# A change to a kernel

A Trainium2 kernel in raw Bass. Each change is traced through the code before it is run; then its result is given, and at the end why.

## The inputs

From the reference program:

~~~python
D_MODEL = 1024
BATCH = 1
SEQ = 256
DEPTH = 1
HEAD_DIM = 64
DILATED_GROUPS = ((128, 1), (512, 4), (2048, 16))
N_DIL = len(DILATED_GROUPS)
HEADS_PER_GROUP = 8
N_ATTN_HEADS = N_DIL * HEADS_PER_GROUP
ATTN_WIDTH = N_ATTN_HEADS * HEAD_DIM
ATTN_OUT_WIDTH = HEADS_PER_GROUP * HEAD_DIM
ATTN_BLOCK = 128
N_REL_BUCKETS = 32
REL_MAX_DISTANCE = 2048
D_INNER = 2 * D_MODEL
SSM_HEAD_DIM = 64
N_SSM_HEADS = D_INNER // SSM_HEAD_DIM
N_SSM_GROUPS = 4
HEADS_PER_SSM_GROUP = N_SSM_HEADS // N_SSM_GROUPS
D_STATE = 128
CONV_WIDTH = 4
SSD_CHUNK = 128
XBC_WIDTH = D_INNER + 2 * N_SSM_GROUPS * D_STATE
N_BRANCHES = 2
D_FF = -(-8 * D_MODEL // (3 * 256)) * 256
IN_PROJ_WIDTH = 3 * ATTN_WIDTH + D_INNER + XBC_WIDTH + N_SSM_HEADS + N_BRANCHES * D_MODEL
EPS = 1e-6
DEPTH_2 = 4
GRID_W = 64
CTX_LEN = 256
N_MIXERS = 3
D_FF_2 = 4 * D_MODEL
GLA_HEADS = 4
GLA_KEY_DIM = D_MODEL // 2
GLA_VAL_DIM = D_MODEL
GLA_DK = GLA_KEY_DIM // GLA_HEADS
GLA_DV = GLA_VAL_DIM // GLA_HEADS
def setup_inputs(seed=0):
    out = dict(first_inputs(seed))
    for name, value in second_inputs(seed + 1).items():
        if name != "x":
            out[name + "_2"] = value
    return out
def setup_inputs(seed=0):
    import zlib
    import numpy as np
    out = dict(_drawn_inputs(seed))
    spreads = {}
    factors = {'norm1_w': 2.782,
     'conv_b': 3.427,
     'ssm_norm_w': 4.72,
     'norm2_w': 3.795,
     'g_norm_mix_2': 5.091,
     'g_norm_mlp_2': 3.401,
     'gla_b_g_2': 4.261,
     'gla_g_head_2': 8.0,
     'conv_b_pw1_2': 43.289,
     'conv_b_dw_2': 37.326,
     'conv_ln_g_2': 43.538,
     'conv_ln_b_2': 178.795,
     'conv_b_pw2_2': 64.0,
     'attn_g_q_2': 28.379,
     'attn_g_k_2': 25.991,
     'd_skip': 2.9}
    for name, (base, spread) in spreads.items():
        noise = np.random.default_rng([zlib.crc32(name.encode()), seed]).standard_normal(out[name].shape)
        drawn = base * np.exp(spread * noise) if base else spread * noise
        out[name] = __import__('jax').numpy.asarray(drawn.astype(out[name].dtype))
    for name, factor in factors.items():
        out[name] = (out[name] * factor).astype(out[name].dtype)
    return out
~~~

## The kernel

This version passes the check below. Parts that the changes do not touch are left out, as marked.

~~~python
from contextlib import ExitStack
import numpy as np
import concourse.bass as bass
from concourse import mybir
F32 = mybir.dt.float32
F32R = mybir.dt.float32r
ALU = mybir.AluOpType
ACT = mybir.ActivationFunctionType
AX = mybir.AxisListType
P = 128
D = 1024
KC = D // P
S = 256
T2 = 2 * S
# ... lines 15 to 17 left out
RAW = 4
SPL = 2
MODU = 24
GAPM = 6
HD = 64
GROUP_HEADS = 8
DILATIONS = (1, 4, 16)
NG = len(DILATIONS)
BUCKETS = 32
# ... lines 27 to 29 left out
DI = 2 * D
SSM_HEADS = DI // HD
SSM_G = 4
NST = 128
XBC = DI + 2 * SSM_G * NST
FF = 2816
FC = FF // P
XC = XBC // P
LAYERS = 4
FF2 = 4 * D
GH = 4
DV = 256
GCH = 64
# ... lines 43 to 48 left out
    at, n = {}, 0
    for name, w in items:
        at[name] = (n, w)
        n += w
    return at, n
VEC, NVEC = layout([
# ... lines 55 to 59 left out
CST, NCST = layout([("ident", P), ("ones", P), ("tri", P), ("blocks", P), ("causal", GCH), ("anticausal", GCH),
# ... lines 61 to 88 left out
    rel = np.zeros((BUCKETS, 384 + NG * 384), np.float32)
# ... lines 90 to 107 left out
class Role:
    def __init__(self, eng, sems):
        self.eng, self.sems, self.n = eng, sems, {}
    def value(self, key):
        return self.n.get(key, 0)
    def next(self, name, k=1, key=None):
        key = key or "w " + name
        self.n[key] = self.n.get(key, 0) + k
        return self.sems[name], self.value(key)
    def made(self, name, k=1):
        self.n["m " + name] = self.n.get("m " + name, 0) + k
        return self.sems[name], k
    def answered(self, made, taken):
        return self.sems[taken], self.value("m " + made)
    def own(self, name):
        return self.sems[name], self.value("m " + name)
SEMS = (["raw_loaded%d" % i for i in range(RAW)] + [
    "first_loaded", "params_loaded", "tables_loaded", "x_loaded", "ctx_loaded", "first_summed", "rel_table", "rel_stored", "rel_loaded0", "rel_loaded1", "wg2_loaded",
    "rope_loaded", "result_ready", "stored",
# ... lines 127 to 133 stand in the diff
    "spread_ready", "gap_ready", "decay_ready", "spread_exp", "mix_ready", "y_ready", "y_taken",
    "zg_ready", "z_ready", "zlog_ready", "cum_ready", "expb_ready", "gaps_ready", "kd_exp", "kd_ready",
# ... lines 136 to 139 left out
def unit_plan():
    u = []
    def run(what, n):
        u.extend((what, k) for k in range(n))
# ... lines 144 to 153 stand in the diff
    for p, n in enumerate((8, 8, 6)):
        run(("ffn_in", p), n)
# ... lines 156 to 174 left out
    ring = []
# ... lines 176 to 190 left out
def mod_beside(what, k):
# ... lines 192 to 195 left out
    if isinstance(what, tuple) and isinstance(what[0], tuple) and what[0][1] < LAYERS - 1 and what[1] < 2:
        (kind, layer), p = what
        n = 8 * p + (4 if kind == "mlp_out" else 0) + k
# ... lines 199 to 204 stand in the diff
    split = [p for p, (what, k) in enumerate(ring) if not is_mod(what)]
    plain = [p for p, (what, k) in enumerate(ring) if is_mod(what)]
    at = {}
# ... lines 208 to 214 left out
def place(nc, ctx):
    b = Buffers()
    def sb(stack, name, shape, dt=F32):
        return stack.enter_context(nc.sbuf_tensor(name, shape, dt))
    b.vec = sb(ctx, "vec", [P, NVEC])
    b.cst = sb(ctx, "cst", [P, NCST])
    b.raw = [sb(ctx, f"raw{i}", [P, KC, UC]) for i in range(RAW)]
    b.whi = [sb(ctx, f"whi{i}", [P, KC, UC], F32R) for i in range(SPL)]
    b.wlo = [sb(ctx, f"wlo{i}", [P, KC, UC], F32R) for i in range(SPL)]
    b.x = sb(ctx, "x", [P, KC, T2])
    b.part = [sb(ctx, f"part{i}", [P, T2]) for i in range(4)]
    b.rstd = sb(ctx, "rstd", [P, T2])
    b.cond = sb(ctx, "cond", [P, KC, 32])
    b.modrow = sb(ctx, "modrow", [P, UC])
    b.mod = [sb(ctx, f"mod{i}", [P, 2 * MODC]) for i in range(2)]
    b.modg = [sb(ctx, f"modg{i}", [P, 2 * KC * 2]) for i in range(2)]
    b.sg = [sb(ctx, f"sg{i}", [P, T2]) for i in range(2)]
# ... lines 232 to 251 stand in the diff
            b.xdt = sb(st, "xdt", [P, 2, DI])
            b.dt = sb(st, "dt", [P, 8, 2, SSM_HEADS])
# ... lines 254 to 259 left out
            b.big = [sb(st, f"big{n}", [P, DI // P, S], F32R) for n in ("hi", "lo")]
            b.ssm_out = sb(st, "ssm_branch_out", [P, KC, S])
    b.xn = [sb(ctx, f"xn{n}", [P, KC, T2], F32R) for n in ("hi", "lo")]
    with ExitStack() as st:
        b.hid = [sb(st, f"hid{n}", [P, KC, T2], F32R) for n in ("hi", "lo")]
# ... lines 265 to 282 left out
    with ExitStack() as st:
# ... lines 284 to 287 left out
        b.pt = [[sb(st, f"pt{i}{j}", [P, 4, P]) for j in range(2)] for i in range(2)]
# ... lines 289 to 294 stand in the diff
    return b.gqk[:, GH + h, :].rearrange("p (a t) -> p a t", t=P) if d else b.kdt0[h % 2][:]
# ... lines 296 to 300 left out
PAIR_STEPS = [(j, qt) for j in range(QH // 2) for qt in (0, 2, 1, 3)]
SCORE_BANKS, TURNED_BANKS, VALUE_BANKS = ((0, 1), (6, 7)), (4, 5), (2, 3)
def loads(nc, b, dram, R, sp):
# ... lines 304 to 306 left out
    sp.dma_start(b.cst[:, o:o + w], dram["cst"][:, o:o + w]).then_inc(R.sems["first_loaded"], 16)
    sp.dma_start(b.vec[:, 0:KC], dram["vec"][:, 0:KC]).then_inc(R.sems["first_loaded"], 16)
    wall, ring = dram["wall"], dram["ring"]
    split, plain, at = places(ring)
    for pos in range(len(ring)):
        if pos >= RAW:
            before = pos - RAW
            if is_mod(ring[before][0]):
                sp.wait_ge(R.sems["mod_rows"], plain.index(before) + 1)
            else:
                sp.wait_ge(R.sems["lo_ready"], split.index(before) + 1)
        sp.dma_start(b.raw[pos % RAW][:].rearrange("p k n -> p (k n)"), wall[pos]) \
            .then_inc(R.sems[f"raw_loaded{pos % RAW}"], 16)
        if pos == 1:
            sp.dma_start(b.vec[:, KC:NVEC], dram["vec"][:, KC:NVEC]).then_inc(R.sems["params_loaded"], 16)
            sp.dma_start(b.cst[:, 0:o], dram["cst"][:, 0:o]).then_inc(R.sems["params_loaded"], 16)
            sp.dma_start(b.cst[:, o + w:NCST], dram["cst"][:, o + w:NCST]).then_inc(R.sems["params_loaded"], 16)
# ... lines 324 to 329 stand in the diff
    sp.wait_ge(R.sems["stored"], 16)
def products(nc, b, R, pe, ring):
    mm = nc.tensor.matmul
    g = {"chunks": 0, "unit": 0, "norms": 0, "mods": 0}
    split, plain, at = places(ring)
    bank = b.bank
    cst = lambda name: b.cst[:, CST[name][0]:CST[name][0] + CST[name][1]]
    ident, ones, tri = cst("ident"), cst("ones"), cst("tri")
    def three(out, w, x, first, last):
        (wh, wl), (xh, xl) = w, x
        mm(out, wh, xh, start=first, stop=False)
        mm(out, wh, xl, start=False, stop=False)
        return mm(out, wl, xh, start=False, stop=last)
    def unit(x, t, kc=KC, k0=0, tokens_out=False, fresh=False, single=False,
# ... lines 344 to 346 left out
        for c in range(1 if single else 2):
# ... lines 348 to 357 left out
            else:
                tiles = t // P // 2
# ... lines 360 to 374 left out
            pe.wait_ge(R.sems["chunk_taken"], g["chunks"] - 1)
# ... lines 376 to 384 left out
    def mods(layer, n, bank_of_sums, first):
        for _ in range(n):
            m = g["mods"]
            pos = plain[m]
# ... lines 389 to 401 left out
    def mod_sums(m, layer, bank_of_sums, first):
        pe.wait_ge(R.sems["mod_rows_taken"], m + 1)
        for c in range(2):
            o = UC + 4 * (m - MODU * layer - first) + 2 * c
            last = mm(bank_of_sums[:, o:o + 2], b.modrow[:, c * P:(c + 1) * P], cst("strips"), start=True, stop=True)
        last.then_inc(*R.made("mod_ready"))
    def stage(n, x, t, fresh=False, beside=None, between=None, **kw):
        for k in range(n):
            what, number = ring[split[g["unit"]]]
            unit(x, t, fresh=fresh and k == 0, between=between and (lambda: between(k)), **kw)
            if beside:
# ... lines 413 to 421 stand in the diff
        g["norms"] += 1
# ... lines 423 to 425 left out
        mm(bank[4][:, 0:t], ones, b.part[(n - 1) % 2][:, 0:t], start=False, stop=True).then_inc(*R.made("sum_ready"))
# ... lines 427 to 432 left out
    stage(6, b.xn1, S, fresh=True)
# ... lines 434 to 436 left out
    for gr in range(NG):
        last = mm(bank[(4, 6, 7)[gr]][0:GROUP_HEADS, 0:384], b.relb[:, gr * GROUP_HEADS:(gr + 1) * GROUP_HEADS],
                  b.rel[:, 0:384], start=True, stop=True)
# ... lines 440 to 501 stand in the diff
        mm(bank[6][:, ct * 64:ct * 64 + 32], tri, b.dt[:, 2, ct, :], start=True, stop=True)
# ... lines 503 to 509 stand in the diff
    for gr in range(SSM_G):
# ... lines 511 to 513 left out
    pe.wait_ge(*R.next("state_taken", SSM_G))
    spread = [5, 6]
    def spread_sums(n):
        ct, quad = n // 8, n % 8
# ... lines 518 to 526 left out
    for ct in range(2):
# ... lines 528 to 535 stand in the diff
            n = ct * 8 + quad
            if quad < 7:
                spread_sums(n + 1)
            pe.wait_ge(*R.next("mix_ready"))
            if n >= 2:
                pe.wait_ge(*R.next("y_taken"))
            for h in range(4):
# ... lines 543 to 546 left out
                if ct:
                    last = mm(out, b.state1[:, head // 8, (head % 8) * HD:(head % 8 + 1) * HD],
# ... lines 549 to 555 stand in the diff
    stage(4, b.big, S, k0=KC, fresh=True)
    stage(8, b.xn1, S)
    stage(4, b.big, S, fresh=True)
    norm_sum(S)
    for p, n in enumerate((8, 8, 6)):
        stage(n, b.xn1, S, fresh=(p == 0))
        stage(4, b.big, S, kc=n, fresh=True)
# ... lines 563 to 587 left out
        def turn(h, c, tiles, out):
            for tt in tiles:
                last = nc.tensor.transpose(out[:, tt * P:(tt + 1) * P], b.go[:, tt, c * P:(c + 1) * P], ident)
            last.then_inc(*R.made("ot_ready"))
# ... lines 592 to 598 left out
        stage(1, b.xn, T2, fresh=True, single=True)
        pe.wait_ge(R.sems["chunk_taken"], 2 * at[("gla_qk", i // 3)])
        stage(4, b.xn, T2, beside=first_gates)
        stage(4, b.xn, T2, tokens_out=True, beside=first_weights)
        for _ in slow_unit(b.xn, t):
            pass
        pe.wait_ge(R.sems["chunk_taken"], 2 * at[("gla_r", i // 3)])
# ... lines 606 to 663 left out
        pe.wait_ge(R.sems["chunk_taken"], 2 * at[("gla_out", i // 3)])
        stage(4, b.xn, t, fresh=True)
    def conv():
        def depthwise(k):
            pe.wait_ge(R.sems["chunk_taken"], 2 * (at["pw1"] + k + 1))
# ... lines 669 to 689 left out
        stage(8, b.xn, T2, fresh=True, between=join_before, beside=depthwise_before)
# ... lines 691 to 697 left out
        stage(4, b.xn, T2, fresh=True)
# ... lines 699 to 730 left out
        def turn(n):
            tiles = 4 if PAIR_STEPS[n][1] < 2 else 2
            for odd in range(2):
                pe.wait_ge(*R.next("diag_ready"))
                if n:
                    pe.wait_ge(*R.next("turned_taken"))
                for i in range(tiles):
                    last = mm(bank[TURNED_BANKS[odd]][:, i * P:(i + 1) * P],
                              b.prob[n % 2][odd][:, i * P:(i + 1) * P], b.diag[n % 2][odd][:], start=True, stop=True)
                last.then_inc(*R.made("turned_ready"))
        def values(n):
            j, qt = PAIR_STEPS[n]
            tiles = range(4) if qt < 2 else range(2, 4)
            pe.wait_ge(R.sems["turned_taken"], turned_before + 2 * (n + 1))
            if n % 4 == 0 and j >= 2:
                pe.wait_ge(R.sems["part_lo"], parts_before + j - 1)
            for i, kt in enumerate(tiles):
                for odd in range(2):
                    base = HD * odd
                    last = mm(bank[VALUE_BANKS[j % 2]][base:base + HD, qt * P:(qt + 1) * P],
                              b.av[:, kt, (j // 2) * HD:(j // 2 + 1) * HD], b.pt[n % 2][odd][:, i, :],
                              start=(i == 0), stop=(i == len(tiles) - 1))
            last.then_inc(*R.made("values_ready"))
        stage(2, b.xn, T2, fresh=True, beside=heads_before)
        stage(1, b.xn, T2, tokens_out=True, beside=lambda k: heads_before(2))
        stage(4, b.xn, T2, beside=lambda k: heads_before(3 + k))
        pe.wait_ge(R.sems["chunk_taken"], 2 * at["att_out"])
# ... lines 758 to 775 left out
        stage(4, b.xn, T2, fresh=True)
# ... lines 777 to 797 left out
def splits_and_functions(nc, b, R, act, ring):
    fn = nc.scalar.activation
    g = {"unit": 0, "taken": 0, "part": 0}
    blocks, plain, at = places(ring)
    bank = b.bank
    def tables():
        nc.scalar.preload_act_table_set("natural_log_exp_and_others")
    def split():
        u = g["unit"]
        pos = blocks[u]
        act.wait_ge(R.sems[f"raw_loaded{pos % RAW}"], 16 * (pos // RAW + 1))
        if u >= SPL:
            act.wait_ge(*R.next("chunk_ready", 2, "hl_free"))
        nc.scalar.copy(b.whi[u % SPL][:], b.raw[pos % RAW][:]).then_inc(*R.made("hi_ready"))
        g["unit"] += 1
    def part(dst, src=None, width=None, by_chunk=None):
        if by_chunk is None:
            act.wait_ge(*R.next("part_ready"))
        else:
            act.wait_ge(R.sems["chunk_taken"], by_chunk)
        src = b.part[g["part"] % 4][:, 0:width] if src is None else src
        nc.scalar.copy(dst, src).then_inc(*R.made("part_hi"))
        g["part"] += 1
    def chunk():
        act.wait_ge(*R.next("chunk_ready", 1, "evac"))
    def room():
        act.wait_ge(R.sems["chunk_taken"], R.value("evac") + (-2))
    def stage(n, body=None, last=False):
        for k in range(n):
            if not (last and k == n - 1):
                split()
            if body is None:
                R.n["evac"] = R.n.get("evac", 0) + 2
            else:
                body(k)
            g["taken"] += 1
    def bank_of(c):
        return bank[2 * (g["taken"] % SPL) + c]
# ... lines 836 to 839 left out
    def squares(src, t, n=KC):
        act.wait_ge(*R.next("norm_input"))
        act.wait_ge(R.sems["part_lo"], R.value("m part_hi"))
        for c in range(n):
            square(c, src(c), t)
# ... lines 845 to 848 left out
                act.wait_ge(R.sems["chunk_taken"], R.value("evac"))
                square(2 * k + c, b.x[:, 2 * k + c, 0:t], t)
        return body
    def rstd(t, width):
# ... lines 853 to 865 left out
    act.wait_ge(R.sems["dve_step"], 1)
    act.wait_ge(R.sems["x_loaded"], 16)
    for c in range(KC):
        if c >= 4:
            act.wait_ge(*R.next("first_summed"))
        fn(b.part[c % 4][:, 0:S], b.x[:, c, 0:S], ACT.Square).then_inc(*R.made("square_ready"))
    rstd_of(S, D)
    split()
    for c in range(KC):
        part(b.xn1[0][:, c, :], width=S)
    act.wait_ge(R.sems["params_loaded"], 48)
# ... lines 877 to 898 stand in the diff
            n, w, bias = 2 * (k % 2) + c, VEC["conv_w"][0] + 4 * (2 * k + c) + 3, VEC["conv_b"][0] + 2 * k + c
            chunk()
# ... lines 901 to 918 left out
    fn(ab, ab, ACT.Exp, scale=-1.0).then_inc(*R.made("act_step"))
    act.wait_ge(*R.own("act_step"))
    fn(ab, ab, ACT.Ln, bias=1.0).then_inc(*R.made("dt_log"))
    act.wait_ge(*R.next("toend_in"))
    fn(b.dt[:, 6, 0, :], b.dt[:, 6, 0, :], ACT.Exp).then_inc(*R.made("toend_exp"))
    for n in range(16):
        act.wait_ge(*R.next("gap_ready"))
        fn(b.gap[n % 2][:], b.gap[n % 2][:], ACT.Exp).then_inc(*R.made("decay_ready"))
        if n >= 8:
            fn(b.part[n % 2][:], bank[5 + n % 2][:], ACT.Exp).then_inc(*R.made("spread_exp"))
    def gates(k):
        for c in range(2):
# ... lines 931 to 939 stand in the diff
    stage(8)
# ... lines 941 to 960 left out
    def operand_parts(i, which, t):
        for c in range(KC):
            act.wait_ge(*R.next("part_ready"))
            p = b.part[g["part"] % 4]
            for s in range(t // S):
                o, sc, sh = s * S, 2 * (which * KC + c) + s, 2 * (3 * which * KC + c) + s
                fn(p[:, o:o + S], p[:, o:o + S], ACT.Identity, scale=b.modg[i % 2][:, sc:sc + 1],
                   bias=b.mod[i % 2][:, sh:sh + 1]).then_inc(*R.made("act_step"))
# ... lines 969 to 1109 left out
                act.wait_ge(R.sems["chunk_taken"], R.value("evac"))
# ... lines 1111 to 1113 left out
        def exponent(n):
            nk = T2 if PAIR_STEPS[n][1] < 2 else S
            act.wait_ge(*R.next("neg_max"))
            for odd in range(2):
                col = 2 * (n % 2) + odd
                fn(b.prob[n % 2][odd][:, 0:nk], bank[SCORE_BANKS[n % 2][odd]][:, 0:nk], ACT.Exp,
                   bias=b.small[:, 20 + col:21 + col], scale=HD ** -0.5,
                   accum_out=b.small[:, 24 + col:25 + col]).then_inc(*R.made("exp_ready"))
# ... lines 1122 to 1167 left out
def halves_and_mixes(nc, b, R, pool, ring, dram):
    tt = nc.gpsimd.tensor_tensor
    g = {"part": 0}
    split, plain, at = places(ring)
    def part(hi, lo, src=None, width=None):
        pool.wait_ge(*R.next("part_hi"))
        src = b.part[g["part"] % 4][:, 0:width] if src is None else src
        tt(lo, src, hi, ALU.subtract).then_inc(*R.made("part_lo"))
        g["part"] += 1
# ... lines 1177 to 1188 left out
    def parts(n, pair, t):
# ... lines 1190 to 1192 left out
    parts(KC, b.xn1, S)
    pool.wait_ge(R.sems["rel_table"], 1)
# ... lines 1195 to 1209 stand in the diff
        last = tt(b.gap[n % 2][:], b.gap[n % 2][:], b.cbm[:, gr:gr + 1, :].to_broadcast([P, 4, P]), ALU.mult)
        if ct:
# ... lines 1212 to 1218 stand in the diff
        for c in range(4 * gr, 4 * gr + 4):
            part(b.big[0][:, c, 0:S], b.big[1][:, c, 0:S], width=S)
# ... lines 1221 to 1231 left out
            pool.wait_ge(R.sems["chunk_taken"], 2 * at[("gla_g1", i // 3)])
# ... lines 1233 to 1251 left out
            pool.wait_ge(R.sems["chunk_taken"], 2 * at["att_k"] + 2)
# ... lines 1253 to 1258 left out
def vectors(nc, b, R, dve, ring):
    ttn, sct, stt, cp = nc.vector.tensor_tensor, nc.vector.tensor_scalar, nc.vector.scalar_tensor_tensor, \
        nc.vector.tensor_copy
    g = {"unit": 0, "taken": 0, "part": 0, "rows": 0}
    blocks, plain, at = places(ring)
    bank = b.bank
    def vec(name, c=0, w=1):
        o = VEC[name][0]
        if isinstance(c, int):
            return b.vec[:, o + c:o + c + w]
        return b.vec[:, bass.ds(c + o, w)]
    def cst(name):
        return b.cst[:, CST[name][0]:CST[name][0] + CST[name][1]]
    def at_chunk(buf, c):
        if isinstance(c, int):
            return buf[:, c, :]
        return buf[:, bass.ds(c, 1), :].rearrange("p a t -> p (a t)")
    def step(ins):
        ins.then_inc(*R.made("dve_step"))
        dve.wait_ge(*R.own("dve_step"))
    def split():
        u = g["unit"]
        dve.wait_ge(*R.next("hi_ready"))
        ttn(b.wlo[u % SPL][:], b.raw[blocks[u] % RAW][:], b.whi[u % SPL][:], ALU.subtract).then_inc(*R.made("lo_ready"))
        g["unit"] += 1
    def part(width):
        if g["part"] >= 4:
            dve.wait_ge(*R.next("part_lo"))
        g["part"] += 1
        return b.part[(g["part"] - 1) % 4][:, 0:width]
# ... lines 1289 to 1291 left out
    def chunk():
        dve.wait_ge(*R.next("chunk_ready"))
    def bank_of(c):
        return bank[2 * (g["taken"] % SPL) + c]
    def stage(n, body, last=False):
        for k in range(n):
            if not (last and k == n - 1):
                split()
            what, number = ring[blocks[g["taken"]]]
            body(k)
            g["taken"] += 1
# ... lines 1303 to 1311 stand in the diff
        if m:
            dve.wait_ge(R.sems["mod_ready"], m)
        cp(b.modrow[:], bank_of_rows[:, 0:UC]).then_inc(*R.made("mod_rows_taken"))
        g["rows"] += 1
    def take_mods(layer, k, n, sums):
        dve.wait_ge(R.sems["mod_ready"], MODU * layer + k + n)
        m = b.mod[layer % 2][:].rearrange("p (m s) -> p m s", s=2)
        ttn(m[:, 2 * k:2 * (k + n), :], sums[:, UC + 4 * k:UC + 4 * (k + n)].rearrange("p (m s) -> p m s", s=2),
            vec("b_mod", layer * MODC + 2 * k, 2 * n).unsqueeze(2).to_broadcast([P, 2 * n, 2]), ALU.add) \
            .then_inc(*R.made("mod_taken"))
        if k + n == MODU:
            dve.wait_ge(*R.own("mod_taken"))
            for which, name in enumerate(("g_mix", "g_mlp")):
                sc = m[:, (1 + 3 * which) * KC:(2 + 3 * which) * KC, :]
                stt(b.modg[layer % 2][:].rearrange("p (n c s) -> p n c s", n=2, s=2)[:, which, :, :], sc, 1.0,
                    vec(name, layer * KC, KC).unsqueeze(2).to_broadcast([P, KC, 2]), ALU.add, ALU.mult) \
                    .then_inc(*R.made("dve_step"))
            dve.wait_ge(*R.own("dve_step"))
# ... lines 1330 to 1366 left out
    stage(6, take_to(b.qk, S, reverse=True))
    dve.wait_ge(*R.next("rel_rows"))
    for gr in range(NG):
        last = ttn(b.reltab[:, gr, :], bank[(4, 6, 7)[gr]][0:GROUP_HEADS, 0:384],
                   b.rel[0:GROUP_HEADS, 384 * (gr + 1):384 * (gr + 2)], ALU.add)
    last.then_inc(*R.made("rel_table"))
    stage(6, take_to(b.qk, S, off=12))
    def take_v(k):
        for c in range(2):
            chunk()
            dst = b.v[:, c, k * UC:(k + 1) * UC] if isinstance(k, int) else b.v[:, c, bass.ds(k * UC, UC)]
# ... lines 1378 to 1425 stand in the diff
    def conv4(k):
        for tap in range(3):
            for c in range(2):
                n, ch = 2 * (k % 2) + c, 2 * k + c
# ... lines 1430 to 1432 left out
                elif tap == 1:
                    dve.wait_ge(R.sems["chunk_taken"], R.value("m chunk_taken") + (c - 1))
                else:
                    dve.wait_ge(R.sems["dve_step"], R.value("m dve_step") + (c - 1))
                ins = stt(b.cacc[n][:], b.cin[n][:, tap:tap + S], vec("conv_w", ch * 4 + tap), b.cacc[n][:],
                          ALU.mult, ALU.add)
                ins.then_inc(*R.made(("chunk_taken", "dve_step", "conv_ready")[tap]))
        if k:
            conv_out(k - 1)
# ... lines 1442 to 1449 stand in the diff
        for c in range(2):
# ... lines 1451 to 1454 left out
    dve.wait_ge(*R.own("chunk_taken"))
    lin, ab = b.dt[:, 0, :, :], b.dt[:, 1, :, :]
    stt(ab, lin, -1.0, lin, ALU.mult, ALU.max).then_inc(*R.made("dt_abs"))
    dve.wait_ge(*R.next("dt_log"))
    step(stt(b.dt[:, 3, :, :], lin, 0.0, ab, ALU.max, ALU.add))
    for ct in range(2):
        last = stt(b.dt[:, 2, ct, :], b.dt[:, 3, ct, :], -1.0, b.dt[:, 7, 0, :], ALU.mult, ALU.mult)
    last.then_inc(*R.made("dta_ready"))
    for ct in range(2):
        for gr in range(SSM_G):
# ... lines 1465 to 1471 left out
        last = cp(b.dt[:, 4 + s, :, :], bank[6][:, 0:128].rearrange("p (c s h) -> p s c h", c=2, s=2)[:, s, :, :])
# ... lines 1473 to 1478 left out
    for gr in range(SSM_G):
# ... lines 1480 to 1489 left out
    def gap(n):
        ct, quad = n // 8, n % 8
# ... lines 1492 to 1499 left out
    for n in range(16):
        if n < 15 and n != 7:
            gap(n + 1)
        ct, quad = n // 8, n % 8
# ... lines 1504 to 1530 stand in the diff
            chunk()
            o = b.ssm_out[:, 2 * (k % 4) + c, :]
            if k < 4:
                cp(o, bank_of(c)[:, 0:S]).then_inc(*R.made("chunk_taken"))
            else:
                ttn(o, bank_of(c)[:, 0:S], o, ALU.add).then_inc(*R.made("chunk_taken"))
    stage(8, take_ssm)
    dve.wait_ge(*R.own("chunk_taken"))
    def take_gates(k):
        for c in range(2):
            R.n["w chunk_ready"] += 1
            dve.wait_ge(*R.next("gate_ready"))
            ch = 2 * (k % 4) + c
# ... lines 1544 to 1578 left out
        for _ in range(2 if ahead else 0):
# ... lines 1580 to 1853 left out
        def pair(j):
            dve.wait_ge(*R.next("values_ready", 4))
            cp(part(T2), bank[VALUE_BANKS[j % 2]][:]).then_inc(*R.made("part_ready"))
# ... lines 1857 to 1897 left out
    ring = unit_plan()
    reltab = nc.dram_tensor("relative_offsets", [GROUP_HEADS, NG, 384], F32, kind="Internal").ap()
# ... lines 1900 to 1903 left out
        sems = {n: ctx.enter_context(nc.semaphore(n)) for n in SEMS}
# ... lines 1905 to 1940 left out
    vec = np.concatenate([cols[n] for n in VEC], axis=1)
# ... lines 1942 to 1952 left out
    ffn_in, ffn_out = a["w_ffn_in"][0], a["w_ffn_out"][0]
# ... lines 1954 to 2023 left out
    relb = np.ascontiguousarray(a["rel_bias"])
    tokens = np.concatenate([a["x"][0], a["ctx_2"][0]])
    x = np.ascontiguousarray(tokens.T.reshape(KC, P, T2).transpose(1, 0, 2))
    cst, rel, rope = constants()
# ... lines 2028 to 2040 left out
~~~

## The check

Each version is built for the chip and then run in the instruction-level simulator with its race detector on. The run must end, and the outputs must be finite and agree with the reference within bounds. A version can fail by a data race, a semaphore race, a deadlock, NaN or inf, wrong values, a read of memory that it has not written, or a refusal by the build. The simulator fills memory that was never written with NaN and refuses most reads of bytes that still belong to an earlier tile. The race detector takes semaphore waits and drains, with what follows from them, as order. Queue order serves between TensorE's matmuls and transposes, except in the row-tile case below; on another engine it does not order a compute instruction's write after an earlier compute instruction's read, whatever the distance. It also counts as data races, when nothing orders them, two engines on one PSUM bank and 32-partition quadrant, reads included; two matmuls from different row tiles of one tiling mode into one bank and quadrant; and two Pool instructions in which different Q7 cores both read or both write the same 16 partitions, the cores being counted from each operand's start partition. A wait on an engine's compute instruction covers its earlier compute instructions. Most reads of SBUF or PSUM bytes last written under another tensor's name are refused, padding included.

## Change 1, to the kernel above

~~~diff
--- before.py
+++ after.py
@@ -127,7 +127,7 @@
     "cond_ready", "mod_ready", "mod_taken", "mod_rows", "mod_rows_taken", "hi_ready", "lo_ready", "chunk_ready", "chunk_taken", "part_ready", "part_hi", "part_lo",
     "dve_step", "act_step", "norm_input", "square_ready", "square_summed", "sum_ready", "stat_read", "rstd_ready",
     "gate_ready", "rel_rows", "cin_ready", "conv_ready", "xbc_ready",
-    "scores_ready", "logits_taken", "neg_max", "exp_ready", "recip_ready", "probs_ready", "turned_ready",
+    "scores_ready", "piece_ready", "fill_taken", "z_sig", "z_gated", "logits_taken", "neg_max", "exp_ready", "recip_ready", "probs_ready", "turned_ready",
     "turned_taken", "values_ready",
     "dt_abs", "dt_log", "dta_ready", "sums_ready", "xs_turned", "xs_taken", "b_turned", "b_taken",
     "toend_in", "toend_exp", "toend_ready", "state_ready", "state_taken", "cb_ready", "cb_taken",
@@ -144,10 +144,10 @@
     run("q", 6)
     run("k", 6)
     run("v", 6)
+    run("z", 8)
     run("attn_branch", 4)
     run("xbc", 12)
     run("dt", 1)
-    run("z", 8)
     run("ssm", 8)
     run("gates", 8)
     run("out", 4)
@@ -199,6 +199,10 @@
         if n < MODU - 2 * GAPM:
             return layer + 1, 2 * GAPM + n
     return None
+def mod_first(layer, m):
+    return 2 * GAPM if layer else 18 if m >= 18 else 0
+def mod_last(layer, m):
+    return m == MODU - 1 or (layer == 0 and m == 17)
 def is_mod(what):
     return isinstance(what, tuple) and what[0] == "mod"
 def places(ring):
@@ -232,20 +236,22 @@
     b.small = sb(ctx, "small", [P, 64])
     with ExitStack() as one:
         b.xn1 = [sb(one, f"xn1{n}", [P, KC, S], F32R) for n in ("hi", "lo")]
-        b.attn_out = sb(one, "attn_branch_out", [P, KC, S])
+        b.z = sb(one, "z", [P, DI // P, S])
         with ExitStack() as st:
-            b.ao = [sb(st, f"ao{n}", [P, 4, S], F32R) for n in ("hi", "lo")]
             b.qk = sb(st, "qk", [P, 2 * AW // P, S])
             b.v = sb(st, "v", [P, 2, AW])
-            b.rel = sb(st, "rel", [BUCKETS, 384 * (1 + NG)])
-            b.relb = sb(st, "relb", [BUCKETS, NG * GROUP_HEADS])
-            b.reltab = sb(st, "reltab", [GROUP_HEADS, NG, 384])
-            b.bias = [sb(st, f"bias{i}", [P, NG, S]) for i in range(2)]
-            b.logits = [sb(st, f"logits{i}", [P, NG, S]) for i in range(2)]
-            b.turned = [sb(st, f"turned{i}", [P, 6, P]) for i in range(2)]
-        b.y = sb(one, "y", [P, DI // P, S])
+            b.ao = [sb(st, f"ao{n}", [P, 4, S], F32R) for n in ("hi", "lo")]
+            b.bias = [sb(st, "bias", [P, 2 * NG, S])[:], b.x[:, 0:2 * NG, S:T2]]
+            with ExitStack() as tables:
+                b.rel = sb(tables, "rel", [BUCKETS, 384 * (1 + NG)])
+                b.relb = sb(tables, "relb", [BUCKETS, NG * GROUP_HEADS])
+                b.reltab = sb(tables, "reltab", [GROUP_HEADS, NG, 384])
+            b.logits = [sb(st, f"logits{i}", [P, 2, NG, S]) for i in range(2)]
+            b.turned = sb(st, "turned", [P, 4 * NG, P])
+        b.attn_out = sb(one, "attn_branch_out", [P, KC, S])
+        b.xs = sb(one, "xs", [P, DI // P, S])
         with ExitStack() as st:
-            b.xbc = sb(st, "xbc", [P, XC, S])
+            b.bc = sb(st, "bc", [P, 2 * SSM_G, S])
             with ExitStack() as cv:
                 b.cin = [sb(cv, f"cin{i}", [P, S + 4]) for i in range(4)]
                 b.cacc = [sb(cv, f"cacc{i}", [P, S]) for i in range(4)]
@@ -289,6 +295,16 @@
         b.diag = [[sb(st, f"diag{i}{j}", [P, P]) for j in range(2)] for i in range(2)]
     b.bank = [ctx.enter_context(nc.psum_tensor(f"bank{i}", [P, 512], F32)) for i in range(8)]
     return b
+PAIRS = [(j, qt) for j in range(GROUP_HEADS // 2) for qt in range(2)]
+PIECES = ((0, 2, 7, 0), (1, 0, 6, 0), (0, 0, 4, 0), (1, 1, 6, S), (0, 1, 4, S), (1, 2, 7, S))
+def turned_groups(qt):
+    tiles = [(odd, gr, kt) for odd in range(2) for gr in range(NG) for kt in range(qt + 1)]
+    return [tiles[n:n + 4] for n in range(0, len(tiles), 4)]
+def diagonal_of(b, n, odd):
+    o = P * (2 * (n % 2) + odd)
+    return b.sg[0][:, o:o + P]
+def xbc_column(b, c):
+    return b.xs[:, c, :] if c < DI // P else b.bc[:, c - DI // P, :]
 def gated_queries(b, h, d):
     return b.gqk[:, h, :] if d else b.qb0[h % 2][:]
 def turned_keys(b, h, d):
@@ -324,6 +340,8 @@
         if pos == RAW - 1:
             sp.dma_start(b.rel[:], dram["rel"]).then_inc(R.sems["tables_loaded"], 16)
             sp.dma_start(b.relb[:], dram["relb"]).then_inc(R.sems["tables_loaded"], 16)
+        if ring[pos] == (("ffn_in", 0), 0):
+            sp.wait_ge(R.sems["logits_taken"], len(PAIRS))
             sp.dma_start(b.x[:, :, S:T2], dram["x"][:, :, S:T2]).then_inc(R.sems["ctx_loaded"], 16)
     sp.wait_ge(*R.next("result_ready"))
     sp.dma_start(dram["out"], b.x[:, :, 0:S]).then_inc(R.sems["stored"], 16)
@@ -413,9 +431,9 @@
                 beside(k)
             mod = mod_beside(what, number)
             if mod:
-                mods(mod[0], 1, bank[5], 2 * GAPM if mod[0] else 0)
-                if mod[1] == MODU - 1:
-                    mod_sums(MODU * (mod[0] + 1) - 1, mod[0], bank[5], 0)
+                mods(mod[0], 1, bank[5], mod_first(*mod))
+                if mod_last(*mod):
+                    mod_sums(MODU * mod[0] + mod[1], mod[0], bank[5], 0)
     def norm_sum(t, n=KC):
         if g["norms"]:
             pe.wait_ge(*R.next("stat_read"))
@@ -440,62 +458,95 @@
     last.then_inc(*R.made("rel_rows"))
     stage(6, b.xn1, S)
     stage(6, b.xn1, S, tokens_out=True)
-    pe.wait_ge(R.sems["chunk_taken"], 2 * at["attn_branch"])
-    steps = [(h, qt) for h in range(GROUP_HEADS) for qt in range(2)]
+    pe.wait_ge(R.sems["chunk_taken"], 2 * at["z"])
+    pe.wait_ge(R.sems["mod_taken"], 1)
+    def beside():
+        for k in range(8):
+            s = g["unit"] % SPL
+            pe.wait_ge(*R.next("lo_ready"))
+            for c in range(2):
+                if k:
+                    pe.wait_ge(R.sems["fill_taken"], 2 * k + c - 1)
+                for r in range(KC):
+                    last = three(bank[2 + c][:, 0:S], [w[s][:, r, c * P:(c + 1) * P] for w in (b.whi, b.wlo)],
+                                 [h[:, r, 0:S] for h in b.xn1], r == 0, r == KC - 1)
+                    if r == KC - 1:
+                        last.then_inc(*R.made("chunk_ready"))
+                        g["chunks"] += 1
+                        R.next("chunk_taken")
+                    if r % 2:
+                        yield
+            g["unit"] += 1
+    def go_on(parts, n):
+        for _ in range(n):
+            next(parts, None)
     def scores(n):
-        h, qt = steps[n]
+        j, qt = PAIRS[n]
         nk = P * (qt + 1)
-        base = HD * (h % 2)
-        if n >= 2:
+        if n:
             pe.wait_ge(*R.next("logits_taken"))
-        for gr in range(NG):
-            c = gr * 4 + h // 2
-            out = bank[4][:, gr * P:(gr + 1) * P] if qt == 0 else \
-                bank[6 + gr // 2][:, (gr % 2) * S:(gr % 2) * S + nk]
-            last = mm(out, b.qk[base:base + HD, c, qt * P:(qt + 1) * P],
+        for odd, gr, o, col in PIECES:
+            c, base = gr * 4 + j, HD * odd
+            if (odd, gr) == (1, 2):
+                pe.wait_ge(*R.own("piece_ready"))
+            last = mm(bank[o][:, col:col + nk], b.qk[base:base + HD, c, qt * P:(qt + 1) * P],
                       b.qk[base:base + HD, 12 + c, 0:nk], start=True, stop=True)
-        last.then_inc(*R.made("scores_ready"))
-    before = R.n["w part_lo"]
+            if (odd, gr) in ((0, 1), (1, 2)):
+                last.then_inc(*R.made("scores_ready"))
+            elif (odd, gr) == (0, 2):
+                last.then_inc(*R.made("piece_ready"))
     def values(n):
-        h, qt = steps[n]
-        kt = qt + 1
-        if n >= 8 and n % 4 == 0:
-            pe.wait_ge(R.sems["part_lo"], before + h // 2 - 1)
-        base = HD * (h % 2)
-        for i in range(NG * kt):
-            col = (i // kt) * GROUP_HEADS * HD + h * HD
-            last = mm(bank[2 + (h // 2) % 2][base:base + HD, qt * P:(qt + 1) * P],
-                      b.v[:, i % kt, col:col + HD], b.turned[n % 2][:, i, :], start=(i == 0),
-                      stop=(i == NG * kt - 1))
-        last.then_inc(*R.made("values_ready"))
+        j, qt = PAIRS[n]
+        pe.wait_ge(R.sems["turned_taken"], sum(len(turned_groups(q)) for _, q in PAIRS[:n + 1]))
+        if qt == 0 and j:
+            pe.wait_ge(R.sems["part_ready"], KC + j)
+        tiles = [(gr, kt) for gr in range(NG) for kt in range(qt + 1)]
+        for i, (gr, kt) in enumerate(tiles):
+            for odd in range(2):
+                base, col = HD * odd, (gr * GROUP_HEADS + 2 * j + odd) * HD
+                last = mm(bank[5][base:base + HD, qt * P:(qt + 1) * P], b.v[:, kt, col:col + HD],
+                          b.turned[:, odd * len(tiles) + i, :], start=(i == 0), stop=(i == len(tiles) - 1))
+                if i == len(tiles) - 1:
+                    last.then_inc(*R.made("values_ready"))
+    def turn(n):
+        j, qt = PAIRS[n]
+        for group in turned_groups(qt):
+            m = R.value("m turned_ready")
+            if m >= 2:
+                pe.wait_ge(R.sems["turned_taken"], m - 1)
+            for i, (odd, gr, kt) in enumerate(group):
+                pe.wait_ge(R.sems["diag_ready"], 2 * n + odd + 1)
+                last = mm(bank[m % 2][:, i * P:(i + 1) * P], b.logits[n % 2][:, odd, gr, kt * P:(kt + 1) * P],
+                          diagonal_of(b, n, odd), start=True, stop=True)
+            last.then_inc(*R.made("turned_ready"))
+    parts = beside()
     scores(0)
-    for n, (h, qt) in enumerate(steps):
-        if n + 1 < len(steps):
+    go_on(parts, 6)
+    for n in range(len(PAIRS)):
+        if n + 1 < len(PAIRS):
             scores(n + 1)
-        kt = qt + 1
-        pe.wait_ge(*R.next("probs_ready"))
-        if n:
-            pe.wait_ge(*R.next("turned_taken"))
-        for i in range(NG * kt):
-            last = nc.tensor.transpose(bank[i // 4][:, (i % 4) * P:(i % 4 + 1) * P],
-                                       b.logits[n % 2][:, i // kt, (i % kt) * P:(i % kt + 1) * P], ident)
-        last.then_inc(*R.made("turned_ready"))
+        go_on(parts, 3)
         if n:
             values(n - 1)
-    pe.wait_ge(*R.next("turned_taken"))
-    values(len(steps) - 1)
+        go_on(parts, 2)
+        turn(n)
+        go_on(parts, 2)
+    go_on(parts, 8 * KC)
+    values(len(PAIRS) - 1)
+    R.next("turned_taken", R.value("m turned_ready"))
+    R.next("diag_ready", 2 * len(PAIRS))
     stage(4, b.ao, S, kc=4, fresh=True)
     stage(12, b.xn1, S)
     stage(1, b.xn1, S, tokens_out=True)
     for ct in range(2):
         for gr in range(SSM_G):
             if gr == 0 and ct == 0:
-                pe.wait_ge(R.sems["chunk_taken"], 2 * at["z"])
+                pe.wait_ge(R.sems["chunk_taken"], 2 * at["ssm"])
             if ct * SSM_G + gr >= 2:
                 pe.wait_ge(*R.next("xs_taken"))
             for c in range(4):
                 last = nc.tensor.transpose(bank[4 + gr % 2][:, c * P:(c + 1) * P],
-                                           b.xbc[:, gr * 4 + c, ct * P:(ct + 1) * P], ident)
+                                           b.xs[:, gr * 4 + c, ct * P:(ct + 1) * P], ident)
             last.then_inc(*R.made("xs_turned"))
     pe.wait_ge(*R.next("dta_ready"))
     for ct in range(2):
@@ -503,7 +554,7 @@
         last = mm(bank[6][:, ct * 64 + 32:ct * 64 + 64], ones, b.dt[:, 2, ct, :], start=True, stop=True)
     last.then_inc(*R.made("sums_ready"))
     for gr in range(SSM_G):
-        last = nc.tensor.transpose(bank[7][:, gr * P:(gr + 1) * P], b.xbc[:, 16 + gr, 0:P], ident)
+        last = nc.tensor.transpose(bank[7][:, gr * P:(gr + 1) * P], b.bc[:, gr, 0:P], ident)
     last.then_inc(*R.made("b_turned"))
     pe.wait_ge(*R.next("xs_taken", 2))
     pe.wait_ge(*R.next("b_taken"))
@@ -528,8 +579,8 @@
         if ct:
             pe.wait_ge(*R.next("cb_taken"))
         for gr in range(SSM_G):
-            last = mm(bank[4][:, gr * P:(gr + 1) * P], b.xbc[:, 16 + gr, ct * P:(ct + 1) * P],
-                      b.xbc[:, 20 + gr, ct * P:(ct + 1) * P], start=True, stop=True)
+            last = mm(bank[4][:, gr * P:(gr + 1) * P], b.bc[:, gr, ct * P:(ct + 1) * P],
+                      b.bc[:, SSM_G + gr, ct * P:(ct + 1) * P], start=True, stop=True)
         last.then_inc(*R.made("cb_ready"))
         spread_sums(ct * 8)
         for quad in range(8):
@@ -549,7 +600,6 @@
                               b.part[2 + n % 2][:, h * P:(h + 1) * P], start=False, stop=True)
             last.then_inc(*R.made("y_ready"))
     pe.wait_ge(*R.next("y_taken", 2))
-    stage(8, b.xn1, S)
     for gr in range(SSM_G):
         norm_sum(S, n=4)
     stage(4, b.big, S, fresh=True)
@@ -877,22 +927,38 @@
     cv = VEC["c"][0]
     fn(b.small[:, 0:16], b.vec[:, cv:cv + 16], ACT.Sigmoid).then_inc(*R.made("gate_ready"))
     stage(18)
-    def exponent(n):
+    def z_column(c):
+        chunk()
+        nc.scalar.copy(b.z[:, 2 * (g["taken"] - at["z"]) + c, :], bank[2 + c][:, 0:S]).then_inc(*R.made("fill_taken"))
+    tables()
+    for n, (j, qt) in enumerate(PAIRS):
+        nk = P * (qt + 1)
         act.wait_ge(*R.next("neg_max"))
-        nk = P * (n % 2 + 1)
-        fn(b.logits[n % 2][:, :, 0:nk], b.logits[n % 2][:, :, 0:nk], ACT.Exp, bias=b.small[:, 20 + n % 2:21 + n % 2],
-           accum_out=b.small[:, 24 + n % 2:25 + n % 2]).then_inc(*R.made("exp_ready"))
-    for n in range(2 * GROUP_HEADS):
-        exponent(n)
+        for odd in range(2):
+            col = 2 * (n % 2) + odd
+            L = b.logits[n % 2][:, odd, :, 0:nk]
+            fn(L, L, ACT.Exp, bias=b.small[:, 20 + col:21 + col], accum_out=b.small[:, 24 + col:25 + col]) \
+                .then_inc(*R.made("exp_ready"))
+        z_column(0)
         act.wait_ge(*R.next("recip_ready"))
-        nk = P * (n % 2 + 1)
-        fn(b.logits[n % 2][:, :, 0:nk], b.logits[n % 2][:, :, 0:nk], ACT.Copy,
-           scale=b.small[:, 28 + n % 2:29 + n % 2]).then_inc(*R.made("probs_ready"))
-        if n % 4 == 1 and n > 1:
-            part(b.ao[0][:, n // 4 - 1, :], width=S)
+        o = CST["ident"][0]
+        for odd in range(2):
+            col = 28 + 2 * (n % 2) + odd
+            fn(diagonal_of(b, n, odd), b.cst[:, o:o + P], ACT.Copy, scale=b.small[:, col:col + 1]) \
+                .then_inc(*R.made("diag_ready"))
+        z_column(1)
+        split()
+        g["taken"] += 1
+        if n >= 3 and n % 2:
+            part(b.ao[0][:, n // 2 - 1, :], width=S)
     part(b.ao[0][:, 3, :], width=S)
     stage(4)
     def conv_in(k):
+        if k < 8:
+            if k >= 4:
+                act.wait_ge(*R.next("z_gated"))
+            fn(b.part[k % 4][:].rearrange("p (a t) -> p a t", t=S), b.z[:, 2 * k:2 * k + 2, :], ACT.Sigmoid) \
+                .then_inc(*R.made("z_sig"))
         if k >= 2:
             act.wait_ge(*R.next("xbc_ready", 2))
         for c in range(2):
@@ -931,9 +997,8 @@
             chunk()
             room()
             fn(b.sg[c][:, 0:S], bank_of(c)[:, 0:S], ACT.Sigmoid).then_inc(*R.made("gate_ready"))
-    stage(8, gates)
     for gr in range(SSM_G):
-        squares(lambda c: b.y[:, 4 * gr + c, :], S, 4)
+        squares(lambda c: b.xs[:, 4 * gr + c, :], S, 4)
         rstd(S, DI // SSM_G)
         for c in range(4):
             part(b.big[0][:, 4 * gr + c, :], width=S)
@@ -1195,15 +1260,15 @@
     tab = dram["reltab"]
     pool.dma_start(tab, b.reltab[:]).then_inc(R.sems["rel_stored"], 16)
     pool.wait_ge(R.sems["rel_stored"], 16)
-    for h in range(GROUP_HEADS):
-        if h >= 2:
-            pool.wait_ge(R.sems["logits_taken"], 2 * (h - 1))
-        window = bass.AP(tensor=tab.tensor, offset=tab.offset + h * NG * 384, ap=[[1, P], [384, NG], [1, S]])
-        pool.dma_start(b.bias[h % 2][:], window).then_inc(R.sems[f"rel_loaded{h % 2}"], 16)
-        if h in (4, 6, 7):
-            c = {4: 0, 6: 1, 7: 2}[h]
-            part(b.ao[0][:, c, 0:S], b.ao[1][:, c, 0:S], width=S)
-    part(b.ao[0][:, 3, 0:S], b.ao[1][:, 3, 0:S], width=S)
+    for j in range(GROUP_HEADS // 2):
+        if j >= 2:
+            pool.wait_ge(R.sems["logits_taken"], 2 * (j - 1))
+        window = bass.AP(tensor=tab.tensor, offset=tab.offset + 2 * j * NG * 384, ap=[[1, P], [384, 2 * NG], [1, S]])
+        pool.dma_start(b.bias[j % 2], window).then_inc(R.sems[f"rel_loaded{j % 2}"], 16)
+        if j == 3:
+            part(b.ao[0][:, 0, 0:S], b.ao[1][:, 0, 0:S], width=S)
+    for c in range(1, 4):
+        part(b.ao[0][:, c, 0:S], b.ao[1][:, c, 0:S], width=S)
     for n in range(16):
         ct, gr = n // 8, n % 8 // 2
         pool.wait_ge(*R.next("decay_ready"))
@@ -1212,7 +1277,7 @@
             pool.wait_ge(*R.next("spread_exp"))
             last = tt(b.part[2 + n % 2][:].rearrange("p (h t) -> p h t", h=4),
                       b.part[n % 2][:].rearrange("p (h t) -> p h t", h=4),
-                      b.xbc[:, 20 + gr:21 + gr, P:2 * P].to_broadcast([P, 4, P]), ALU.mult)
+                      b.bc[:, SSM_G + gr:SSM_G + gr + 1, P:2 * P].to_broadcast([P, 4, P]), ALU.mult)
         last.then_inc(*R.made("mix_ready"))
     for gr in range(SSM_G):
         sum_squares(S, 4)
@@ -1303,9 +1368,9 @@
             beside = mod_beside(what, number)
             if beside:
                 take_rows(bank[5])
-                if beside[1] == MODU - 1:
-                    m = 2 * GAPM if beside[0] else 0
-                    take_mods(beside[0], m, MODU - m, bank[5])
+                if mod_last(*beside):
+                    m = mod_first(*beside)
+                    take_mods(beside[0], m, beside[1] + 1 - m, bank[5])
     def take_rows(bank_of_rows):
         m = g["rows"]
         dve.wait_ge(R.sems["mod_rows"], m + 1)
@@ -1378,48 +1443,55 @@
             cp(dst, bank_of(c)[:, 0:UC]).then_inc(*R.made("chunk_taken"))
     stage(6, take_v)
     def front(n):
-        h, qt = n // 2, n % 2
-        nk = P * (qt + 1)
-        L = b.logits[n % 2]
-        dve.wait_ge(*R.next("scores_ready"))
+        j, qt = PAIRS[n]
+        nk, o, col = P * (qt + 1), P - P * qt, 2 * (n % 2)
+        L, bias = b.logits[n % 2], b.bias[j % 2].rearrange("p (o g) k -> p o g k", o=2)
+        dve.wait_ge(*R.next("scores_ready", 2))
         if qt == 0:
-            dve.wait_ge(*R.next(f"rel_loaded{h % 2}", 16))
-        o = P - P * qt
-        if qt == 0:
-            stt(L[:, :, 0:nk], bank[4][:, 0:NG * P].rearrange("p (g k) -> p g k", g=NG), HD ** -0.5,
-                b.bias[h % 2][:, :, o:o + nk], ALU.mult, ALU.add).then_inc(*R.made("logits_taken"))
-        else:
-            stt(L[:, 0:2, :], bank[6][:].rearrange("p (g k) -> p g k", g=2), HD ** -0.5,
-                b.bias[h % 2][:, 0:2, o:o + nk], ALU.mult, ALU.add).then_inc(*R.made("dve_step"))
-            stt(L[:, 2, :], bank[7][:, 0:nk], HD ** -0.5, b.bias[h % 2][:, 2, o:o + nk],
-                ALU.mult, ALU.add).then_inc(*R.made("logits_taken"))
-            dve.wait_ge(*R.own("dve_step"))
+            dve.wait_ge(*R.next(f"rel_loaded{j % 2}", 16))
+        for odd in range(2):
+            stt(L[:, odd, 0:2, 0:nk], bank[4 + 2 * odd][:].rearrange("p (g k) -> p g k", g=2)[:, :, 0:nk], HD ** -0.5,
+                bias[:, odd, 0:2, o:o + nk], ALU.mult, ALU.add).then_inc(*R.made("dve_step"))
+        stt(L[:, :, 2, 0:nk], bank[7][:].rearrange("p (o k) -> p o k", o=2)[:, :, 0:nk], HD ** -0.5,
+            bias[:, :, 2, o:o + nk], ALU.mult, ALU.add).then_inc(*R.made("logits_taken"))
+        dve.wait_ge(*R.own("dve_step"))
         dve.wait_ge(*R.own("logits_taken"))
-        step(nc.vector.tensor_reduce(b.small[:, 16 + n % 2:17 + n % 2], L[:, :, 0:nk], AX.XY, ALU.max))
-        sct(b.small[:, 20 + n % 2:21 + n % 2], b.small[:, 16 + n % 2:17 + n % 2], -1.0, None, ALU.mult) \
+        for odd in range(2):
+            nc.vector.tensor_reduce(b.small[:, 16 + col + odd:17 + col + odd], L[:, odd, :, 0:nk], AX.XY, ALU.max) \
+                .then_inc(*R.made("dve_step"))
+        dve.wait_ge(*R.own("dve_step"))
+        sct(b.small[:, 20 + col:22 + col], b.small[:, 16 + col:18 + col], -1.0, None, ALU.mult) \
             .then_inc(*R.made("neg_max"))
     def pair(c):
-        dve.wait_ge(*R.next("values_ready", 4))
+        dve.wait_ge(R.sems["values_ready"], 4 * (c + 1))
         cp(part(S).rearrange("p (a t) -> p a t", t=P),
-           bank[2 + c % 2][:, 0:S].rearrange("p (a t) -> p a t", t=P)[:, :, ::-1]).then_inc(*R.made("part_ready"))
+           bank[5][:, 0:S].rearrange("p (a t) -> p a t", t=P)[:, :, ::-1]).then_inc(*R.made("part_ready"))
     front(0)
-    for n in range(16):
-        kt = n % 2 + 1
-        dve.wait_ge(*R.next("exp_ready"))
-        nc.vector.reciprocal(b.small[:, 28 + n % 2:29 + n % 2], b.small[:, 24 + n % 2:25 + n % 2]) \
+    for n, (j, qt) in enumerate(PAIRS):
+        col = 2 * (n % 2)
+        dve.wait_ge(*R.next("exp_ready", 2))
+        nc.vector.reciprocal(b.small[:, 28 + col:30 + col], b.small[:, 24 + col:26 + col]) \
             .then_inc(*R.made("recip_ready"))
-        if n < 15:
+        if n + 1 < len(PAIRS):
             front(n + 1)
-        dve.wait_ge(*R.next("turned_ready"))
-        n0 = min(4, NG * kt)
-        turned = b.turned[n % 2]
-        last = cp(turned[:, 0:n0, :], bank[0][:, 0:n0 * P].rearrange("p (a t) -> p a t", t=P))
-        if kt == 2:
-            last = cp(turned[:, 4:6, :], bank[1][:, 0:2 * P].rearrange("p (a t) -> p a t", t=P))
-        last.then_inc(*R.made("turned_taken"))
-        if n % 4 == 0 and n:
-            pair(n // 4 - 1)
-    pair(3)
+        if n:
+            dve.wait_ge(R.sems["values_ready"], 2 * n)
+        at_tile = 0
+        for group in turned_groups(qt):
+            m = R.value("w turned_ready")
+            dve.wait_ge(*R.next("turned_ready"))
+            cp(b.turned[:, at_tile:at_tile + len(group), :],
+               bank[m % 2][:, 0:len(group) * P].rearrange("p (a t) -> p a t", t=P)).then_inc(*R.made("turned_taken"))
+            at_tile += len(group)
+        if n >= 2 and qt == 0:
+            pair(j - 1)
+        split()
+        g["taken"] += 1
+    pair(GROUP_HEADS // 2 - 1)
+    R.next("values_ready", 2 * len(PAIRS))
+    R.n["w chunk_ready"] += 16
+    dve.wait_ge(R.sems["fill_taken"], 16)
+    cp(b.small[:, 62:63], b.small[:, 63:64]).then_inc(*R.made("chunk_taken", 16))
     stage(4, take_to(b.attn_out, S))
     for c in range(4):
         step(nc.vector.memset(b.cin[c][:, 0:3], 0.0))
@@ -1442,8 +1514,12 @@
     def conv_out(k):
         for c in range(2):
             dve.wait_ge(*R.next("gate_ready"))
-            ttn(at_chunk(b.xbc, k * 2 + c), b.cacc[2 * (k % 2) + c][:], b.sg[c][:, (k % 2) * S:(k % 2 + 1) * S],
+            ttn(xbc_column(b, k * 2 + c), b.cacc[2 * (k % 2) + c][:], b.sg[c][:, (k % 2) * S:(k % 2 + 1) * S],
                 ALU.mult).then_inc(*R.made("xbc_ready"))
+        if k < 8:
+            dve.wait_ge(*R.next("z_sig"))
+            z = b.z[:, 2 * k:2 * k + 2, :]
+            ttn(z, z, b.part[k % 4][:].rearrange("p (a t) -> p a t", t=S), ALU.mult).then_inc(*R.made("z_gated"))
     stage(12, conv4)
     conv_out(11)
     def take_dt(k):
@@ -1504,27 +1580,22 @@
         dve.wait_ge(*R.next("y_ready"))
         for c in range(2):
             ch = quad * 2 + c
-            last = stt(b.y[:, ch, ct * P:(ct + 1) * P], b.xbc[:, ch, ct * P:(ct + 1) * P], vec("dskip", ch),
-                       bank[n % 2][:, c * P:(c + 1) * P], ALU.mult, ALU.add)
+            y = b.xs[:, ch, ct * P:(ct + 1) * P]
+            last = stt(y, y, vec("dskip", ch), bank[n % 2][:, c * P:(c + 1) * P], ALU.mult, ALU.add)
         last.then_inc(*R.made("y_taken"))
+        dve.wait_ge(*R.own("y_taken"))
+        y = b.xs[:, 2 * quad:2 * quad + 2, ct * P:(ct + 1) * P]
+        ttn(y, y, b.z[:, 2 * quad:2 * quad + 2, ct * P:(ct + 1) * P], ALU.mult).then_inc(*R.made("dve_step"))
         if n == 7:
             cb()
             gap(8)
-    dve.wait_ge(*R.own("y_taken"))
-    def take_z(k):
-        for c in range(2):
-            chunk()
-            dve.wait_ge(*R.next("gate_ready"))
-            y = at_chunk(b.y, k * 2 + c)
-            step(ttn(y, y, b.sg[c][:, 0:S], ALU.mult))
-            ttn(y, bank_of(c)[:, 0:S], y, ALU.mult).then_inc(*R.made("chunk_taken"))
-    stage(8, take_z)
+    dve.wait_ge(*R.own("dve_step"))
     for gr in range(SSM_G):
         x_ready()
         dve.wait_ge(*R.next("rstd_ready"))
         for c in range(4):
             ch = 4 * gr + c
-            stt(part(S), b.y[:, ch, :], vec("ssm_norm", ch), b.rstd[:, 0:S], ALU.mult, ALU.mult) \
+            stt(part(S), b.xs[:, ch, :], vec("ssm_norm", ch), b.rstd[:, 0:S], ALU.mult, ALU.mult) \
                 .then_inc(*R.made("part_ready"))
     def take_ssm(k):
         for c in range(2):
~~~

### Trace

1. The diff, hunk by hunk.
- SEMS gains `piece_ready`, `fill_taken`, `z_sig`, `z_gated`.
- The eight z units move before `attn_branch`.
- `mod_first`/`mod_last` split the layer 0 modulation at m = 17.
- Placement: `b.z` is new. `b.bias[1]` becomes a view of `b.x[:, 0:6, S:T2]`. rel tables share bytes with the logits. `turned` is single. y is folded into `b.xs`. `b.bc` is new.
- Helpers: `PAIRS`, `PIECES`, `turned_groups`, `diagonal_of` (in `b.sg[0]`), `xbc_column`.
- SP: the context load moves to the first ffn_in unit.
- PE: the attention loop works on head pairs, with a z-product generator beside it (banks 2/3; scores 4/6/7; turned 0/1; values 5). The state part reads `b.xs`/`b.bc`, and the late z stage goes.
- ACT: two exps, two diagonals, z evacuation and a split per step; z sigmoid in `conv_in`.
- Pool: windows of two heads.
- DVE: new `front`, `pair` and loop with a split, a +16 on `chunk_taken`, z gating, in-place y.

2. Modulation. `mod_sums` is still called with offset 0, so m = 17 goes to bank 5 columns 256+68 onwards. `take_mods(0, 0, 18, bank[5])` reads columns 256 to 328. PE then waits `mod_taken` 1 before values use bank 5. `mod_taken` now gets two increments in layer 0. The body of `mods` is left out, so nothing further can be said.

3. Placement. Do early logits writes hit live tables? The tables take 6144+96+4608 bytes and logits0 starts where rel starts. DVE `front(0)` waits `rel_loaded0`, a DMA that Pool issues after `rel_stored` 16. That in turn follows `rel_table`, which follows `rel_rows`. These waits close it. Bias slot 1 is read under the name x. SP waits `logits_taken` 8 before loading the context over it, and `front(7)` is the eighth increment.

4. Scores and row tiles. Pieces of odd 0 start at partition 0 and those of odd 1 at 64, so they are two row tiles. Banks 4 and 6 each hold one parity. Bank 7 holds both: (0,2) first, then (1,2) behind `pe.wait_ge(*R.own("piece_ready"))`. The PSUM page calls for exactly such synchronisation between row tiles sharing a bank. The next step's bank 7 write follows `logits_taken`, which DVE gives after both `scores_ready` increments. Ordered.

5. Split counts before the attention loop. ACT prints one `split()` before its xn1 parts, then `stage(18)`, one split per trip: units 0 to 18, `hi_ready` 19. Could a hidden second initial split put it further ahead? `stage(..., last=True)` drops just one split at the end of the program, so the lead over the units is one. DVE's stage has the same form and its own split waits `hi_ready`, so before the loop DVE has at most `lo_ready` 19. If it wanted 20 there, it would block ahead of `front(0)`, while ACT's twentieth split sits behind `neg_max`. Unit 18 is z unit 0; unit 19 is z unit 1.

6. PE generator. `beside()` yields at `if r % 2: yield`, so r = 1, 3, 5, 7: four yields per c, eight per unit. Call 1 emits the wait for `lo_ready` 19 and products r = 0, 1. Call 4 ends chunk 0 and call 8 ends chunk 1. Call 9 leaves unit 0, increments `g["unit"]`, emits `pe.wait_ge(*R.next("lo_ready"))` at value 20, then the `fill_taken` 1 wait, then products of unit 1.

7. How many calls come before `turn(0)`? PE emits `scores(0)`, `go_on(parts, 6)`: calls 1 to 6. At n = 0 it emits `scores(1)`, then `go_on(parts, 3)`: calls 7, 8, 9. There is no values step at n = 0. Only then comes `turn(0)`. The wait for `lo_ready` 20 therefore stands in PE's stream ahead of every `turned_ready` increment.

8. Who makes `lo_ready` 20? DVE at n = 0: waits `exp_ready` 2, reciprocal, `front(1)` (needs `scores_ready` 4, issued by PE before call 7), then for the first group of `turned_groups(0)` does `dve.wait_ge(*R.next("turned_ready"))`, value 1. Six tiles give groups of 4 and 2, so `turned_ready` 1 and 2 are both awaited. The `split()` with `lo_ready` 20 stands after that loop.
ACT at n = 0 gets through: exps, `z_column(0)` on chunk 37 (call 4), recip, diagonals, `z_column(1)` on chunk 38 (call 8), split of unit 19 with `hi_ready` 20. Its `hl_free` wait of 36 is met. ACT's half is thus ready, but DVE is stopped before its subtraction.
PE needs `lo_ready` 20, which needs DVE to pass `turned_ready` 2, which needs `turn(0)`, which is behind PE's wait. Each engine executes its stream in order, so this is a closed cycle that no timing breaks.

9. Is the count an artefact of later slack? Before `turn(1)` the calls are 6+5+5 = 16, all within units 0 and 1, whose last is call 16. Before `turn(2)` they are 18+5 = 23 of 24. Later trips before turn(3), with 30 of 32, also fit. Only n = 0 oversteps, 9 against 8, and it is the first trip. Could `lo_ready` be raised elsewhere? It is made only in DVE's `split()`, once per unit.

10. Remaining places, briefly. `b.turned` is rewritten after `values_ready` 2n, and PE's values(n-1) stands before turn(n). Logits slot n+1 and diagonal slot n are reused only after DVE has seen the turned groups of step n-1. Bank 5 reuse waits `part_ready` KC+j, which `pair(j-1)` makes. The z sigmoids write `b.part[k % 4]` from k = 4 on behind `z_gated` 1 to 4. Their first use follows a `chunk_ready` of `attn_branch`, whose products need `part_lo`.

11. Does `cp(b.small[:, 62:63], b.small[:, 63:64])` read a written column? No printed line writes column 63, and DVE's opening is left out. It could be a read of unwritten bytes, but it stands after the loop and is never reached.

12. Weighing. The cycle in steps 6 to 8 is certain on every schedule and is met in the first attention step, ahead of the `cp` of step 11. The forecast is a deadlock: PE on `lo_ready` 20, DVE on `turned_ready` 1, ACT then on the next `neg_max` or chunk.

Verdict before the run: it deadlocks (chance of passing: 6 in 100).

### Result

The version deadlocked.

~~~text
DeadlockException: Deadlock detected!
simulate(): machine quiescent with 13 timeline(s) still parked — deadlock:
  Core 0: PE waits for DVE, DVE waits for PE.
  Core 0: PE is stuck at I-2048 (EventSemaphore, just before kernel.py:358): lo_ready (Sem124) is 19 and must be >= 20. DVE I-24079 (TensorTensor, kernel.py:1347) would add 1, but comes 2 instructions after I-24075, where DVE is stuck; 262 more instructions would add to it.
  Core 0: DVE is stuck at I-24075 (TensorCopy, kernel.py:1483): turned_ready (Sem153) is 0 and must be >= 1. PE I-2074 (Matmult, kernel.py:519) would add 1, but comes 22 instructions after I-2048, where PE is stuck; 83 more instructions would add to it.
  C
~~~

## Trying a fix

Steps 6 to 8 found it: PE's `lo_ready` 20 is call 9, before the first `turned_ready`. Step 9 missed the converse: `turn(6)` follows 51 calls, but `diag_ready` 13 sits behind `z_column(0)`, needing call 52. A repair needs 8n+4 to 8n+8 calls before each `turn(n)`.

~~~diff
--- before.py
+++ after.py
@@ -522,5 +522,5 @@
     parts = beside()
     scores(0)
-    go_on(parts, 6)
+    go_on(parts, 5)
     for n in range(len(PAIRS)):
         if n + 1 < len(PAIRS):
@@ -531,5 +531,5 @@
         go_on(parts, 2)
         turn(n)
-        go_on(parts, 2)
+        go_on(parts, 3)
     go_on(parts, 8 * KC)
     values(len(PAIRS) - 1)
~~~

Calls before `turn(n)` become 8n+8: unit n is complete, so ACT reaches its diagonals and split, and unit n+1 is entered only after the turns that DVE needs. The generator ends normally after call 64. No space or semaphore changes. The remaining risk is a fault formerly hidden: column 63 of `b.small`, which no printed line writes, the layer 0 modulation split, or `mod_taken` waits in left-out lines. Chance of passing: 60 in 100.

The patched version deadlocked.

~~~text
DeadlockException: Deadlock detected!
simulate(): machine quiescent with 13 timeline(s) still parked — deadlock:
  Core 0: DVE waits for PE, PE waits for DVE.
  Core 0: DVE is stuck at I-24075 (TensorCopy, kernel.py:1483): turned_ready (Sem153) is 0 and must be >= 1. PE I-2068 (Matmult, kernel.py:519) would add 1, but comes 16 instructions after I-2048, where PE is stuck; 83 more instructions would add to it.
  Core 0: PE is stuck at I-2048 (EventSemaphore, just before kernel.py:358): lo_ready (Sem124) is 19 and must be >= 20. DVE I-24079 (TensorTensor, kernel.py:1347) would add 1, but comes 2 instructions after I-24075, where DVE is stuck; 262 more instructions would add to it.
  C
~~~

### A second try, on top of the first

The cause was right, but the count and so the patch fell short: PE still wants `lo_ready` 20 while DVE wants `turned_ready` 1. The `go_on(parts, 2)` after `values(n - 1)` is indented with the loop body, not under `if n:`, so it also runs at n = 0. The first patch therefore made 5+3+2 = 10 calls before `turn(0)`, and the failing version 6+3+2 = 11. Unit 1 begins at call 9. The message agrees: its 16 instructions are calls 9 and 10, six products each, and the first group's four turns; before it was 22, three calls and four. Eight calls a step are now made, so every trip but the last was two calls too far. The repair must lower the start by two, to reach exactly 8n+8 before `turn(n)`.

~~~diff
--- before.py
+++ after.py
@@ -522,5 +522,5 @@
     parts = beside()
     scores(0)
-    go_on(parts, 5)
+    go_on(parts, 3)
     for n in range(len(PAIRS)):
         if n + 1 < len(PAIRS):
~~~

Before `turn(0)` there are 3+3+2 = 8 calls, and each step adds 3+3+2. So `turn(n)` follows the whole of unit n, which frees ACT's diagonals and its split, and precedes the wait for the next `lo_ready`. Call 64 stands before `turn(7)`. Space and counts stay as they were. What the deadlock may have hidden remains: column 63 of `b.small`, which no printed line writes, and likely waits in left-out lines on `mod_taken`. Chance of passing: 66 in 100.

The patched version passed the check.

The run confirms that with both patches no wait cycle is left in the simulator; no chip ran it, and the second patch was never tested alone. It cures the fault, giving up three z calls before `turn(0)`. `go_on(parts, 8 * KC)` now issues nothing.

The first try's "`turn(6)` follows 51 calls" is false: 53, past call 52. `turn(7)` follows 60 and needs 60, so step 9 missed no converse fault. "Calls before `turn(n)` become 8n+8" was 8n+10. "must lower the start by two" is too strict: 8n+4 suffices.

## Why change 1 failed

The rule is that of in-order streams: PE may not wait for a unit's `lo_ready` ahead of a signal that DVE needs before its `split()` of that unit. The code's waits give it. Before the change the attention loop held no z products and no `lo_ready` wait.

A chip would hang too, though that is not run: each engine has its own instruction stream and meets the others only through semaphores, as the Trainium skill's architecture page says.

The trace in hindsight. The forecast was right. Steps 6 and 8 decided it; step 7 has the order right but not the count.
- Step 7: "Only then comes `turn(0)`", after calls 7, 8, 9. The unconditional `go_on(parts, 2)` also precedes it, so there are 11 calls.
- Step 9: "the calls are 6+5+5 = 16". A trip makes 7 calls, so 18 precede `turn(1)`, against a limit of 16.
- Step 9: "18+5 = 23 of 24" is 25 of 24, and "30 of 32" is 32 of 32.
- Step 9: "Only n = 0 oversteps, 9 against 8". It is 11 against 8, and n = 1 and n = 2 overstep as well.

Steps 2 and 11 rested on left-out lines. The patched version keeps the split modulation and the read of column 63, so neither fails this check.

To carry over. When filler products are interleaved by a generator, count its yields up to each signal of the main work, unconditional calls included, for every trip. Compare them with the point where the filler first waits for something its partner makes only after that signal. Check the lower limit too: the filler that must be issued before the main work's next wait can be met.
